# A change to a kernel

A Trainium2 kernel in raw Bass. Each change is traced through the code before it is run; then its result is given, and at the end why.

## The inputs

From the reference program:

~~~python
D_MODEL = 1024
BATCH = 1
SEQ = 256
DEPTH = 2
GRID_W = 64
CTX_LEN = 256
HEAD_DIM = 64
ATTN_WIDTH = D_MODEL // 2
N_Q_HEADS = ATTN_WIDTH // HEAD_DIM
N_KV_HEADS = N_Q_HEADS // 4
GQA_GROUP = N_Q_HEADS // N_KV_HEADS
KV_WIDTH = N_KV_HEADS * HEAD_DIM
POOL_WINDOWS = (2, 4, 8, 16)
N_POOL_GROUPS = len(POOL_WINDOWS)
POOL_WIDTH = D_MODEL // 4
POOL_GROUP = POOL_WIDTH // N_POOL_GROUPS
N_FOURIER_GROUPS = 4
FOURIER_WIDTH = D_MODEL // 4
FOURIER_GROUP = FOURIER_WIDTH // N_FOURIER_GROUPS
MIX_WIDTH = ATTN_WIDTH + POOL_WIDTH + FOURIER_WIDTH
Q_END = ATTN_WIDTH
K_END = Q_END + KV_WIDTH
KV_END = K_END + KV_WIDTH
POOL_END = KV_END + POOL_WIDTH
IN_WIDTH = POOL_END + FOURIER_WIDTH
D_FF = -(-8 * D_MODEL // (3 * 256)) * 256
Q_BLOCK = 128
ROPE_THETA = 10000.0
EPS = 1e-6
CONV_WIDTH = 512
CONV_K = 31
N_HEADS = 8
QK_DIM = 64
V_DIM = 2 * QK_DIM
ATTN_WIDTH_2 = N_HEADS * V_DIM
QK_COLS = N_HEADS * 2 * QK_DIM
D_FF_2 = 4 * D_MODEL
ROPE_BASE = 10000.0
CONV_OFF = 0
def setup_inputs(seed=0):
    out = dict(first_inputs(seed))
    for name, value in second_inputs(seed + 1).items():
        if name != "x":
            out[name + "_2"] = value
    return out
def setup_inputs(seed=0):
    import zlib
    import numpy as np
    out = dict(_drawn_inputs(seed))
    spreads = {}
    factors = {'b_ada': 2.813,
     'g_mix': 5.12,
     'g_ffn': 3.017,
     'q_gain': 8.0,
     'k_gain': 8.0,
     'pool_scale': 7.207,
     'norm1_g_2': 8.0,
     'b_gate_2': 64.0,
     'q_norm_g_2': 28.929,
     'k_norm_g_2': 25.067,
     'lam_q_2': 3.752,
     'lam_k_2': 3.771,
     'attn_norm_g_2': 64.0,
     'b_dw_2': 64.0,
     'conv_ln_g_2': 64.0,
     'conv_ln_b_2': 64.0,
     'norm2_g_2': 6.733}
    for name, (base, spread) in spreads.items():
        noise = np.random.default_rng([zlib.crc32(name.encode()), seed]).standard_normal(out[name].shape)
        drawn = base * np.exp(spread * noise) if base else spread * noise
        out[name] = __import__('jax').numpy.asarray(drawn.astype(out[name].dtype))
    for name, factor in factors.items():
        out[name] = (out[name] * factor).astype(out[name].dtype)
    return out
~~~

## The kernel

This version passes the check below. Parts that the changes do not touch are left out, as marked.

~~~python
from contextlib import ExitStack
import numpy as np
import concourse.bass as bass
from concourse import mybir
P = 128
F32 = mybir.dt.float32
F32R = mybir.dt.float32r
ALU = mybir.AluOpType
ACT = mybir.ActivationFunctionType
AX_X = mybir.AxisListType.X
D = 1024
KD = D // P
NX = 256
NT = 512
HD = 64
FF1 = 2816
FF2 = 4096
CONV_K = 31
PAD = CONV_K // 2
EPS = 1e-6
GRID_W = 64
WINDOWS = (2, 4, 8, 16)
PPAD = 8
RAW = 4
HL = 4
AHEAD = 3
UNIT = 1024
ADA_BANKS = 3
LAYERS = 4
LAM_INIT = [0.8 - 0.6 * float(np.exp(-0.3 * i)) for i in range(2)]
class Step:
    by_k = False
    def __init__(self, kind=None, i=None, number=None, layer=None, src=None, k0=None, nk=None, n=None, role=None, m=None,
                 gain=None, func=None, dst=None, dst_free=None, other=None, free=None, gate=None, wk0=None, tile=None,
                 k=None, ready=None, mat=None, q=None, slot=None, slot_free=None, norm_done=None, block=None, item=None,
                 bank=None, half=None, which=None, stream=None, what=None, idx=None, h=None, j=None, glu=None, ev=None,
                 first=None, qslot=None, kslot=None, vslot=None, c0=None, keys=None, steps=None, units=None,
                 blocks=None, place=None, total=None, psum=None, sq=None, r=None, made=None,
                 ox=None):
        self.kind, self.i, self.number, self.layer, self.src, self.k0 = kind, i, number, layer, src, k0
        self.nk, self.n, self.role, self.m, self.gain, self.func = nk, n, role, m, gain, func
        self.dst, self.dst_free, self.other, self.free, self.gate, self.wk0 = dst, dst_free, other, free, gate, wk0
        self.tile, self.k, self.ready, self.mat, self.q, self.slot = tile, k, ready, mat, q, slot
        self.slot_free, self.norm_done, self.block, self.item, self.bank, self.half = slot_free, norm_done, block, item, bank, half
        self.which, self.stream, self.what, self.idx, self.h, self.j = which, stream, what, idx, h, j
        self.glu, self.ev, self.first, self.qslot, self.kslot, self.vslot = glu, ev, first, qslot, kslot, vslot
        self.c0, self.keys, self.steps, self.units, self.blocks, self.place = c0, keys, steps, units, blocks, place
        self.total, self.psum, self.sq, self.r, self.made, self.ox = total, psum, sq, r, made, ox
VEC = {}
def _columns():
    at = 0
    for layer in range(LAYERS):
        first = layer < 2
        names = [("b_ada", 48), ("g1", 8), ("g2", 8), ("qg", 1), ("kg", 1)]
        names += [("pscale", 2)] if first else [("b_gate", 16), ("og", 1), ("b_dw", 4), ("ln_g", 4), ("ln_b", 4), ("w_dw", 4 * CONV_K)]
        for name, n in names:
            VEC[layer, name] = (at, at + n)
            at += n
    return at
NVEC = _columns()
def hidden_groups(layer):
    n = (FF1 if layer < 2 else FF2) // P
    return [list(range(a, min(a + 8, n))) for a in range(0, n, 8)]
def plan():
    steps, raw, blocks = [], [], []
    c = {}
    counts = {}
    last = {}
    used = {}
    def signal(name, n=1):
        c[name] = c.get(name, 0) + n
        return name, c[name]
    def take(resource, slots, release):
        n = used.get(resource, 0)
        used[resource] = n + 1
        slot = n % slots
        before = last.get((resource, slot))
        last[resource, slot] = release
        return slot, before
    def use_aux(s):
        s.aux_value = signal("aux_read")[1]
        s.aux_free = ("aux_read", s.aux_value - 1)
        s.rd = after("aux_read")
    def step(kind, **kw):
        s = Step(kind=kind, i=counts.get(kind, 0), **kw)
        counts[kind] = s.i + 1
        steps.append(s)
        return s
    def after(name):
        return name, c.get(name, 0)
    def wb(layer, mat, m, src, k0, nk, n, role, **kw):
        w = len(blocks)
        s = step("wb", number=w, layer=layer, src=src, k0=k0, nk=nk, n=n, role=role, m=m, **kw)
        blocks.append((mat, m, kw.get("wk0", 0), nk))
        s.src_ready = after("act_ready" if src == "act" else "mix_ready")
        release = {"q": "out_act", "v": "out_act", "pool": "out_act", "sg": "out_act", "sig": "out_act"}.get(role, "out_dve")
        rel = signal(release)
        s.out, s.out_free = take("out", 2, rel)
        s.rel = rel
        return s
    def finish_mix(s, n=1):
        s.mix = signal("mix_ready", n)
    def qk_block(layer, mat, m, n, gain):
        s = wb(layer, mat, m, "act", 0, KD, n, "q", gain=gain)
        s.sq_free = last.get(("sq", 0))
        s.qg, s.qg_free = take("qg", 2, None)
        return s
    def rstd(k, n, ready, mat="ones", sq="sq", q=None):
        s = step("rstd", k=k, n=n, ready=ready, mat=mat, sq=sq, q=q)
        use_aux(s)
        s.y_free = last.get(("y", 0))
        s.ms_free = after("rstd_done")
        if q:
            s.block = q.layer // 2
            s.exp_free = last.get(("exp", 0))
            s.turned = signal("turn_ready")
            signal("turn_read")
        return s
    def newton(r):
        s = step("newton", r=r, n=r.n)
        r.done = signal("rstd_done")
        last[r.sq, 0] = r.done
        return r
    def qk_norm(q):
        return rstd(HD, q.n, q.rel, "heads", q=q)
    def qk_finish(r, dst, slot, dst_free):
        q = r.q
        step("turn", q=q, block=q.layer // 2)
        newton(r)
        s = step("rope", q=q, n=q.n, dst=dst, slot=slot, dst_free=dst_free, norm_done=r.done, block=q.layer // 2)
        s.done = signal("qk_ready")
        last["qg", q.qg] = s.done
        last["y", 0] = s.done
        return s
    def scores(item):
        item.sc = signal("score_exp")
        _, item.sc_free = take("sc", 1, item.sc)
        last["exp", 0] = item.sc
        item.turn_free = after("turn_read")
        item.e, item.e_free = take("e", 2, None)
        item.s_done = signal("scores_done")
        last["qT", item.qslot] = item.s_done
        step("S", item=item)
    def normalize(item):
        item.p_ready = signal("p_ready")
        step("N", item=item)
    def turn_probs(item):
        s = step("T", item=item)
        s.pt = []
        for h in range(2 if item.first else 1):
            ev = signal("pt_read")
            pt, free = take("pt", 2 if item.first else 1, ev)
            pts, pts_free = take("pts", 2, None)
            s.pt.append(Step(bank=pt, free=free, ev=ev, slot=pts, slot_free=pts_free))
        last["e", item.e] = s.pt[-1].ev
        item.pt = s.pt
    def values(item):
        s = step("PV", item=item)
        item.pv_done = signal("pv_done")
        for p in item.pt:
            last["pts", p.slot] = item.pv_done
        s.pv_free = last.get(("pv", 0))
    def outputs(item):
        s = step("O", item=item)
        if item.first:
            s.hi = signal("lin_hi")
        else:
            s.o_free = last.get(("o", item.oslot))
        last["pv", 0] = signal("mix_ready") if item.first else signal("o_ready")
        item.o_done = last["pv", 0]
    def attend(items, fills):
        nonlocal before
        n = 2 * len(items)
        for j, item in enumerate(items):
            part = lambda k: [g for a in fills[k * len(fills) // n:(k + 1) * len(fills) // n] for g in [a()]]
            if before:
                turn_probs(before)
            scores(item)
            part(2 * j)
            normalize(item)
            if before:
                values(before)
            part(2 * j + 1)
            if before:
                outputs(before)
            before = item
    before = None
    def attend_last():
        nonlocal before
        turn_probs(before)
        values(before)
        outputs(before)
        before = None
    def transpose(src, made, v_slot, v_free):
        s = step("tt", src=src, n=made.n, ready=made.rel, slot=v_slot, slot_free=v_free)
        s.ev = signal("pt_read")
        s.pt, s.pt_free = take("pt", 2 if made.layer < 2 else 1, s.ev)
        last[src, 0] = s.ev
        return s
    def ada(layer, bank, half, k, psum="sc"):
        s = step("ada", layer=layer, bank=bank, half=half, k=k, psum=psum)
        s.used = signal("ada_used")
        raw.append(("ada", s))
        if (half, k) == (0, 0):
            s.sc_free = last.get(("sc", 0)) if psum == "sc" else last.get(("pt", 1))
        if (half, k) == (1, KD - 1):
            s.mods = signal("mods_read")
            last[("sc", 0) if psum == "sc" else ("pt", 1)] = s.mods
            signal("mods_ready")
        return s
    def ada_list(layer, banks=range(ADA_BANKS)):
        return [(layer, b, h, k) for b in banks for h in range(2) for k in range(KD)]
    def norm_square(m, n, ready):
        s = step("nacc", m=m, n=n, ready=ready)
        s.sq_done = signal("square_done")
        if m:
            s.acc = signal("square_added")
            s.qg, s.qg_free = take("qg", 2, s.acc)
        else:
            s.sq_free = last.get(("sq", 0))
        return s
# ... lines 222 to 234 left out
    def resid(layer, mat, m, k0, nk, n, gate, squares=False, **kw):
        s = wb(layer, mat, m, "mix", k0, nk, n, "resid", gate=gate, **kw)
        s.mods = ("mods_ready", layer * ADA_BANKS + (2 if gate == 16 else 3))
        return s
    def spread(main, fill):
        n = len(main)
        done = 0
        for j, f in enumerate(main):
            f()
            upto = (j + 1) * len(fill) // n
            for g in fill[done:upto]:
                g()
            done = upto
    def ffn(layer, n, fill, next_n):
        first = layer < 2
        todo = []
        groups = hidden_groups(layer)
        state = {}
        def up(g, j, tile, half):
            def go():
                if first:
                    if half == 0:
                        s = wb(layer, "w_gate", tile, "act", 0, KD, n, "sg", func=ACT.Silu)
                        s.qg, s.qg_free = take("sgl", 2, None)
                        state["sg"] = s
                        return
                    s = wb(layer, "w_up", tile, "act", 0, KD, n, "hid")
                    s.other = state["sg"]
                    last["sgl", s.other.qg] = s.rel
                else:
                    s = wb(layer, "w_mlp1", tile, "act", 0, KD, n, "sqr")
                    s.relu = signal("relu_done")
                    s.sg, s.sg_free = take("sgl", 2, s.rel)
                s.hf, s.hf_free = take("hf", 2, None)
                s.j = j
                s.mix_free = ("wb_done", state["down_end"]) if "down_end" in state else None
                s.mix_free = s.mix_free or ("wb_done", state.get("w_out_end", 0))
                s.hi = signal("hid_hi")
                finish_mix(s)
                last["hf", s.hf] = s.mix
            return go
        def down(g, m):
            def go():
                k0 = groups[g][0]
                s = resid(layer, "w_down", m, 0, len(groups[g]), n, 40, wk0=k0)
                s.by_k = True
                if m == KD - 1:
                    state["down_end"] = len(blocks)
                if g == len(groups) - 1 and next_n:
                    norm_square(m, next_n, s.rel)
            return go
        state["w_out_end"] = len(blocks)
        for g, tiles in enumerate(groups):
            for j, t in enumerate(tiles):
                todo.append(up(g, j, t, 0))
                if first:
                    todo.append(up(g, j, t, 1))
            todo += [down(g, m) for m in range(KD)]
        spread(todo, [lambda a=a: ada(*a) for a in fill])
    def q_items(first, qslot, kslot, vslot, tile, context, ready):
        out = []
        for stream in range(2 if context else 1):
            for qt in range(2):
                c0 = stream * NX + qt * P
                keys = (NX, NT) if stream else (0, NT)
                out.append(Step(first=first, qslot=qslot, kslot=kslot, vslot=vslot, tile=tile, c0=c0,
                                           keys=keys, ready=ready))
        return out
    def layer_first(layer, ada_head=()):
        both = layer == 0
# ... lines 305 to 309 left out
        held = {}
        def block(name, *args):
            def go():
                held[name] = qk_block(layer, *args) if name[0] in "kq" else w(*args[:-1], **args[-1])
            return go
        def turn_norm(name):
            def go():
                held[name, "r"] = qk_norm(held[name])
            return go
        def finish(name, dst, slot):
            def go():
                held[name, "done"] = qk_finish(held[name, "r"], dst, slot, last.get((dst, slot))).done
            return go
        four = [None, None]
        def four_block(i):
            def go():
                four[i] = w("w_fr", i, n, "v", dst="ff", dst_free=last.get(("ff", 0)))
            return go
        def four_transpose(i):
            def go():
                four[i].t = transpose("ff", four[i], ("ft", 0), last.get(("ft", 0)))
            return go
        def four_tokens(i, stream):
            def go():
                s = step("dft", stream=stream, ready=four[i].t.ev, free=last.get(("uc", 0)) if stream == 0 else None)
                use_aux(s)
                last["ft", 0] = s.rd
                four[i].u = s.rd
            return go
        def four_channels(i):
            def go():
                s = step("dfc", n=n, ready=four[i].u, free=last.get(("fd", 0)))
                use_aux(s)
                last["uc", 0] = s.rd
                four[i].f = s.rd
            return go
        made = {}
        def mix_linear(kind, i):
            def go():
                s = step("lin", what=kind, idx=i, n=n, ready=four[i].f if kind == "w_four" else made["windows"].done)
                s.layer = layer
                use_aux(s)
                s.hf, s.hf_free = take("lf", 1, None)
                s.hi = signal("lin_hi")
                s.tile = (4 if kind == "w_pool" else 6) + i
                if kind == "w_pool":
                    last["pd", 0] = s.rd
                else:
                    last["fd", 0] = s.rd
                made[kind, i] = s
            return go
        def mix_low(kind, i):
            def go():
                s = step("linlo", made=made[kind, i])
                finish_mix(s)
                last["lf", 0] = s.mix
            return go
        def pool_block(i):
            def go():
                made["pool", i] = w("w_pl", i, n, "pool", dst_free=last.get(("pu", 0)))
            return go
        def windows():
            pw = step("windows", n=n, ready=made["pool", 1].rel, free=last.get(("pd", 0)))
            pw.done = signal("windows_done")
            last["pu", 0] = pw.done
            made["windows"] = pw
        def v_turn():
            held["vt"] = transpose("vf", held["v"], ("v", 0), last.get(("v", 0))).ev
        head = [block("k", "w_k", 0, NT, "kg"),
                block("v", "w_v", 0, NT, "v", dict(dst="vf", dst_free=last.get(("vf", 0)))),
                turn_norm("k"), pool_block(0), v_turn, finish("k", "kT", 0), pool_block(1),
                block("q0", "w_q", 0, n, "qg"), windows, four_block(0), turn_norm("q0"), four_transpose(0), finish("q0", "qT", 0)]
        spread(head, ada_head)
        streams = range(2 if both else 1)
        work = [four_tokens(0, st) for st in streams] + [four_channels(0), mix_linear("w_four", 0), four_block(1),
                mix_low("w_four", 0), four_transpose(1)] + [four_tokens(1, st) for st in streams]
        work += [four_channels(1), mix_linear("w_four", 1), mix_linear("w_pool", 0)]
        work = work[:-1] + [mix_low("w_four", 1)] + work[-1:] + [mix_low("w_pool", 0), mix_linear("w_pool", 1), mix_low("w_pool", 1)]
        per = -(-len(work) // 4)
# ... lines 389 to 403 left out
    def layer_second(layer, ada_head=()):
        both = layer == 2
        n = NT if both else NX
        norm(layer, 1, NT)
        w = lambda mat, m, n, role, **kw: wb(layer, mat, m, "act", 0, KD, n, role, **kw)
        glu = []
        for t in range(4):
            g = w("w_cg", t, n, "sg", func=ACT.Sigmoid)
            g.qg, g.qg_free = take("sgl", 2, None)
            a = w("w_ca", t, n, "glu", other=g, free=last.get(("cz", 0)))
            last["sgl", g.qg] = a.rel
            glu.append(a)
        taps = [(t,) for t in range(CONV_K)]
        state = {"tap": 0}
        def conv_tap():
            if state["tap"] < CONV_K:
                s = step("tap", j=state["tap"], n=n, layer=layer, glu=glu[-1].rel)
                s.done = signal("tap_done", 4)
                state["tap"] += 1
        def conv_norm():
            s = step("lnm", n=n, layer=layer)
            s.sq_free = last.get(("sq", 0))
            s.sum = signal("ln_sum")
            s.taps = after("tap_done")
            use_aux(s)
            s.sqs = signal("ln_sq", 4)
            s.vs = signal("ln_sum")
            s.qg_free = [last.get(("qg", 0)), last.get(("qg", 1))]
            r = newton(rstd(512, n, s.vs))
            s = step("lnx", n=n, layer=layer, norm_done=r.done)
            s.x0 = c.get("ln_x", 0)
            signal("ln_x", 4)
            s.h0 = c.get("ln_h", 0)
            signal("ln_h", 4)
            finish_mix(s, 4)
            last["y", 0] = s.mix
            last["qg", 0] = last["qg", 1] = s.mix
        def gated(mat, gate_tile, m, k0, nk, role):
            g = w("w_gt", gate_tile, n, "sig", tile=gate_tile)
            g.qg, g.qg_free = take("qg", 2, None)
            y = wb(layer, mat, m, "mix", k0, nk, n, role, other=g)
            if role == "yattn":
                y.done = signal("s_done")
            last["qg", g.qg] = y.rel
        held = {}
        def head_work(h):
            def k_block():
                held["k", h] = qk_block(layer, "w_k", h, NT, "kg")
            def v_block():
                held["v", h] = w("w_v", h, NT, "v", dst="vf", dst_free=last.get(("vf", 0)))
            def q_block():
                held["q", h] = qk_block(layer, "w_q", h, n, "qg")
            def k_norm():
                held["k", h] = qk_norm(held["k", h])
            def q_norm():
                held["q", h] = qk_norm(held["q", h])
            def k_done():
                held["kr", h] = qk_finish(held["k", h], "kT", h % 2, last.get(("kT", h % 2)))
            def v_turn():
                held["vt", h] = transpose("vf", held["v", h], ("v", h % 2), last.get(("v", h % 2)))
            def q_done():
                held["qr", h] = qk_finish(held["q", h], "qT", h % 2, last.get(("qT", h % 2)))
            return [k_block, v_block, k_norm, v_turn, k_done, q_block, q_norm, q_done]
        def out_norm(h):
            def square():
                s = step("osq", n=n, slot=h % 2)
                s.ready = held["o", h]
                s.sq_free = last.get(("sqo", 0))
                s.done = signal("o_squared")
                held["os", h] = s.done
            def total():
                held["or", h] = rstd(P, n, held["os", h], sq="sqo")
            def scale():
                r = newton(held["or", h])
                s = step("ox", n=n, h=h, norm_done=r.done, layer=layer, slot=h % 2)
                s.x = signal("ox_ready")
                s.hi = signal("ox_hi")
                last["y", 0] = s.x
                s.mix_free = None if h < 4 else ("wb_done", state["yconv_end"])
                held["ox", h] = s
            def low():
                s = step("oxlo", ox=held["ox", h])
                finish_mix(s)
                last["o", h % 2] = s.mix
            return [square, total, scale, low]
        def tapped(fills):
            return [g for f in fills for g in (f, conv_tap)]
        ada_left = [lambda a=a: ada(*a, psum="pt") for a in ada_head]
        for f in head_work(0):
            f()
            conv_tap()
        for h in range(8):
            if h == 4:
                while state["tap"] < CONV_K:
                    conv_tap()
                conv_norm()
                for m in range(KD):
                    gated("w_conv_out", m, m, 4, 4, "yconv")
                state["yconv_end"] = len(blocks)
            its = q_items(False, h % 2, h % 2, h % 2, h, both, (held["kr", h].done, held["qr", h].done, held["vt", h].ev))
            for it in its:
                it.layer = layer
                it.oslot = h % 2
            def mark(h=h):
                held["o", h - 1] = after("o_ready")
            nxt = head_work(h + 1) if h < 7 else [lambda: None] * 8
            k_block, v_block, k_norm, v_turn, k_done, q_block, q_norm, q_done = nxt
            old = out_norm(h - 1) if h else [lambda: None] * 4
            fills = [[k_block], [v_block, k_norm, k_done]]
            late = [[old[0], q_block], [old[1], v_turn, old[2]], [q_norm], [old[3]], [q_done], []]
            if len(its) == 2:
                late = [[old[0], q_block, old[1], v_turn], [old[2], q_norm, old[3], q_done]]
            groups = fills + late
            ada_now = ada_left[:48 // 3] if h < 3 else []
            ada_left = ada_left[len(ada_now):]
            for j, g in enumerate(groups):
                g.append(conv_tap)
                a, b = j * len(ada_now) // len(groups), (j + 1) * len(ada_now) // len(groups)
                g += ada_now[a:b]
                if g[0] not in (k_block,):
                    g.append(conv_tap)
                if j == 2 and h:
                    g.insert(0, mark)
            attend(its, [lambda g=g: [f() for f in g] for g in groups])
            last["kT", h % 2] = after("scores_done")
            last["v", h % 2] = ("pv_done", c.get("pv_done", 0) + 1)
        attend_last()
        held["o", 7] = after("o_ready")
        for f in out_norm(7):
# ... lines 533 to 565 left out
    def split_upto(n):
        nonlocal w_at
        while w_at < min(n, len(blocks)):
            stream.append(("w", w_at))
            w_at += 1
# ... lines 571 to 592 left out
    return Step(steps=steps, units=units, blocks=blocks, place=place, total=c)
PLAN = plan()
def build(nc, xin, ctx2, vec, cvec, lamv, wsmall, const, stream, out):
    plan_ = PLAN
    steps, blocks, place = plan_.steps, plan_.blocks, plan_.place
    raw_entries = [e for e in plan_.units if e[0] != "ctx2"]
    with ExitStack() as ctx:
        def sb(name, shape, dt=F32):
            return ctx.enter_context(nc.sbuf_tensor(name, shape, dt))
        def bank(name):
            return ctx.enter_context(nc.psum_tensor(name, [P, 512], F32))
# ... lines 604 to 609 left out
        w_hi = sb("w_hi", [P, HL, UNIT], F32R)
        w_lo = sb("w_lo", [P, HL, UNIT], F32R)
# ... lines 612 to 627 left out
        sq = sb("sq", [P, NT])
# ... lines 629 to 637 left out
        outb = [bank("out0"), bank("out1")]
# ... lines 639 to 643 left out
        def part(n):
            at[0] += n
            return consts[:, at[0] - n:at[0]]
        ident, ones, heads = part(P), part(P), part(P)
# ... lines 648 to 667 left out
        sq_o = spare[:, 0:NT]
        o_rows = [o_t[:, :], spare[:, NT:2 * NT]]
        ada_turn = stage[:, 4336:4848]
        turned = scb[1][:, 0:NX]
        def col(layer, name, j=0, n=1):
            a = VEC[layer, name][0] + j
            return vecs[:, a:a + n]
# ... lines 675 to 679 left out
        S = {n: ctx.enter_context(nc.semaphore(n)) for n in names}
        landed = [ctx.enter_context(nc.semaphore(f"landed{j}")) for j in range(RAW)]
        block = ctx.enter_context(nc.Block())
        def wait(eng, what):
            if what is not None and what[1] > 0:
                eng.wait_ge(S[what[0]], what[1])
        def wait_landed(eng, r):
            eng.wait_ge(landed[r % RAW], 16 * (r // RAW + 1))
        def halves(n):
            return range(n // NX)
        last_block = len(blocks)
        @block.sync
        def _(sp):
# ... lines 693 to 697 left out
            for kind, what in plan_.units:
# ... lines 699 to 706 left out
                if r >= RAW:
                    before = raw_entries[r - RAW]
                    if before[0] == "w":
                        sp.wait_ge(S["lo_ready"], before[1] + 1)
                    else:
                        sp.wait_ge(S["ada_used"], before[1].used[1])
# ... lines 713 to 717 left out
            for s in steps[-KD:]:
                wait(sp, s.rel)
                sp.dma_start(out[s.m * P:(s.m + 1) * P, :], x[:, s.m, 0:NX]).then_inc(S["stored"], 16)
            sp.wait_ge(S["stored"], 16 * KD)
        @block.tensor
        def _(pe):
            seen = {"act": 0, "mix": 0}
            def need(src, name, value):
                if value > seen[src]:
                    seen[src] = value
                    pe.wait_ge(S[name], value)
            for s in steps:
                if s.kind == "lam":
                    pe.wait_ge(S["const_in"], 16)
                    pe.wait_ge(S["lam_ready"], 1)
                    nc.tensor.matmul(pvb[:, 0:4], ones[0:HD, :], lam_prod[:, :], start=True, stop=True).then_inc(S["lam_ready"], 1)
                elif s.kind == "ada":
                    if (s.half, s.k) == (0, 0):
# ... lines 736 to 740 left out
                    ada_bank = scb[0] if s.psum == "sc" else ptb[1]
                    u = raw[:, s.r % RAW, :].rearrange("p (m q j) -> p q m j", q=4, j=32)
                    for q in range(4):
                        ins = nc.tensor.matmul(ada_bank[32 * q:32 * q + 2, s.half * NX:(s.half + 1) * NX],
                                               cv[:, s.layer // 2, s.k, :], u[:, q], start=(s.k == 0), stop=(s.k == KD - 1))
                    ins.then_inc(S["ada_used"], 1)
                elif s.kind == "wb":
                    hi, lo = (act_hi, act_lo) if s.src == "act" else (mix_hi, mix_lo)
                    slot = s.number % HL
                    wait(pe, s.out_free)
                    pe.wait_ge(S["lo_ready"], s.number + 1)
                    ps = outb[s.out][:, 0:s.n]
                    name, ready = s.src_ready
                    in_order = s.src == "act" or s.by_k
                    for k in range(s.nk):
                        need(s.src, name, ready - s.nk + k + 1 if in_order else ready)
                        wl = w_lo[:, slot, k * P:(k + 1) * P]
                        wh = w_hi[:, slot, k * P:(k + 1) * P]
                        xh = hi[:, s.k0 + k, 0:s.n]
                        nc.tensor.matmul(ps, wl, xh, start=(k == 0), stop=False)
                        nc.tensor.matmul(ps, wh, lo[:, s.k0 + k, 0:s.n], start=False, stop=False)
                        ins = nc.tensor.matmul(ps, wh, xh, start=False, stop=(k == s.nk - 1))
                    ins.then_inc(S["wb_done"], 1)
                elif s.kind == "rstd":
                    wait(pe, s.ready)
                    wait(pe, s.aux_free)
                    m = heads if s.mat == "heads" else ones
                    squares = sq if s.sq == "sq" else sq_o
                    nc.tensor.matmul(aux[:, 0:s.n], m, squares[:, 0:s.n], start=True, stop=True).then_inc(S["aux_ready"], 1)
                    if s.q:
                        wait(pe, s.exp_free)
                        nc.tensor.matmul(turned, swap[s.block], qg[:, s.q.qg, 0:NX], start=True, stop=True)\
                            .then_inc(S["turn_ready"], 1)
                elif s.kind == "tt":
                    src = vf if s.src == "vf" else f_in
                    wait(pe, s.ready)
                    wait(pe, s.pt_free)
                    for t in range(s.n // P):
# ... lines 779 to 805 left out
                elif s.kind == "S":
# ... lines 807 to 809 left out
                    wait(pe, it.sc_free)
                    wait(pe, it.turn_free)
                    a, b = it.keys
                    for h in range(2):
# ... lines 814 to 839 left out
                elif s.kind == "lnm":
                    pe.wait_ge(S["ln_sum"], s.sum[1])
                    wait(pe, s.aux_free)
                    nc.tensor.matmul(aux[:, 0:s.n], ones, sq[:, 0:s.n], start=True, stop=True).then_inc(S["aux_ready"], 1)
        @block.scalar
        def _(act):
            chain = [0]
            tables = [None]
            def exp_tables():
                if tables[0] != "exp":
                    nc.scalar.preload_act_table_set("natural_log_exp_and_others")
                    tables[0] = "exp"
            def link(ins):
                chain[0] += 1
                ins.then_inc(S["act_seq"], 1)
                act.wait_ge(S["act_seq"], chain[0])
            def split_hi(number):
                if number >= last_block:
                    return
                wait_landed(act, place[number])
                if number >= HL:
                    act.wait_ge(S["wb_done"], number - HL + 1)
                n = blocks[number][3] * P
                nc.scalar.copy(w_hi[:, number % HL, 0:n], raw[:, place[number] % RAW, 0:n]).then_inc(S["hi_ready"], 1)
            act.wait_ge(S["vec_in"], 48)
            nc.scalar.activation(cv[:, :, :, :], cv[:, :, :, :], ACT.Silu).then_inc(S["silu_ready"], 1)
            for s in steps:
# ... lines 867 to 872 left out
                elif s.kind == "wb":
                    split_hi(s.number + AHEAD)
                    ps = outb[s.out][:, 0:s.n]
                    if s.role == "q":
                        wait(act, s.sq_free)
                        wait(act, s.qg_free)
                        act.wait_ge(S["wb_done"], s.number + 1)
                        nc.scalar.activation(sq[:, 0:s.n], ps, ACT.Square)
                        nc.scalar.activation(qg[:, s.qg, 0:s.n], ps, ACT.Copy, scale=col(s.layer, s.gain)).then_inc(S["out_act"], 1)
                    elif s.role == "v":
                        wait(act, s.dst_free)
                        act.wait_ge(S["wb_done"], s.number + 1)
                        dst = vf if s.dst == "vf" else f_in
                        nc.scalar.copy(dst[:, 0:s.n], ps).then_inc(S["out_act"], 1)
                    elif s.role == "pool":
                        wait(act, s.dst_free)
                        act.wait_ge(S["wb_done"], s.number + 1)
                        nc.scalar.copy(p_in[:, s.m, 0:s.n // NX, PPAD:PPAD + NX],
                                       ps.rearrange("p (s n) -> p s n", n=NX)).then_inc(S["out_act"], 1)
                    elif s.role == "sg":
                        wait(act, s.qg_free)
                        act.wait_ge(S["wb_done"], s.number + 1)
                        tables[0] = None
                        nc.scalar.activation(e_t[:, s.qg, 0:s.n], ps, s.func).then_inc(S["out_act"], 1)
                    elif s.role == "sig":
                        wait(act, s.qg_free)
                        act.wait_ge(S["wb_done"], s.number + 1)
                        tables[0] = None
                        nc.scalar.activation(qg[:, s.qg, 0:s.n], ps, ACT.Sigmoid, bias=col(s.layer, "b_gate", s.tile))\
                            .then_inc(S["out_act"], 1)
                    elif s.role == "hid":
                        act.wait_ge(S["out_dve"], s.rel[1])
                        wait(act, s.mix_free)
                        nc.scalar.copy(mix_hi[:, s.j, 0:s.n], e_t[:, 2 + s.hf, 0:s.n]).then_inc(S["hid_hi"], 1)
                    elif s.role == "sqr":
                        wait(act, s.sg_free)
                        act.wait_ge(S["wb_done"], s.number + 1)
                        nc.scalar.activation(e_t[:, s.sg, 0:s.n], ps, ACT.Relu).then_inc(S["relu_done"], 1)
                        act.wait_ge(S["out_dve"], s.rel[1])
                        wait(act, s.mix_free)
                        nc.scalar.copy(mix_hi[:, s.j, 0:s.n], e_t[:, 2 + s.hf, 0:s.n]).then_inc(S["hid_hi"], 1)
                elif s.kind == "nacc":
# ... lines 915 to 920 left out
                    if s.m:
                        wait(act, s.qg_free)
                        nc.scalar.activation(qg[:, s.qg, 0:s.n], x[:, s.m, 0:s.n], ACT.Square).then_inc(S["square_done"], 1)
                    else:
                        wait(act, s.sq_free)
                        nc.scalar.activation(sq[:, 0:s.n], x[:, s.m, 0:s.n], ACT.Square).then_inc(S["square_done"], 1)
                elif s.kind == "rstd":
                    act.wait_ge(S["aux_read"], s.aux_value)
# ... lines 929 to 932 left out
                    squares = sq if s.sq == "sq" else sq_o
                    nc.scalar.activation(squares[:, 0:s.n], rs[:, 0:s.n], ACT.Square).then_inc(S["guess_ready"], 1)
                elif s.kind == "nx":
                    wait(act, s.mods)
# ... lines 937 to 977 left out
                    it = s.item
                    act.wait_ge(S["pv_done"], it.pv_done[1])
                    nc.scalar.copy(mix_hi[:, it.tile, it.c0:it.c0 + P], pvb[:, 0:P]).then_inc(S["lin_hi"], 1)
                elif s.kind == "osq":
                    wait(act, s.ready)
                    wait(act, s.sq_free)
                    nc.scalar.activation(sq_o[:, 0:s.n], o_rows[s.slot][:, 0:s.n], ACT.Square).then_inc(S["o_squared"], 1)
                elif s.kind == "ox":
                    act.wait_ge(S["ox_ready"], s.x[1])
                    wait(act, s.mix_free)
                    nc.scalar.activation(mix_hi[:, s.h, 0:s.n], o_rows[s.slot][:, 0:s.n], ACT.Copy, scale=col(s.layer, "og")).then_inc(S["ox_hi"], 1)
                elif s.kind == "lnm":
                    act.wait_ge(S["aux_read"], s.aux_value)
                    for f in s.qg_free:
                        wait(act, f)
                    for t, dst in enumerate((sq, qg[:, 0, :], qg[:, 1, :], ms)):
                        nc.scalar.activation(dst[:, 0:s.n], z_sum[:, t, 0:s.n], ACT.Square).then_inc(S["ln_sq"], 1)
                elif s.kind == "lnx":
                    for t in range(4):
# ... lines 997 to 1009 left out
            def link(ins):
                chain[0] += 1
                ins.then_inc(S["pool_seq"], 1)
                pool.wait_ge(S["pool_seq"], chain[0])
# ... lines 1014 to 1042 left out
            def link(ins):
                chain[0] += 1
                ins.then_inc(S["dve_seq"], 1)
                dve.wait_ge(S["dve_seq"], chain[0])
            def split_lo(number):
                if number >= last_block:
                    return
                dve.wait_ge(S["hi_ready"], number + 1)
                n = blocks[number][3] * P
                nc.vector.tensor_tensor(w_lo[:, number % HL, 0:n], raw[:, place[number] % RAW, 0:n],
                                        w_hi[:, number % HL, 0:n].bitcast(F32), ALU.subtract).then_inc(S["lo_ready"], 1)
            def hidden_lo():
                if held:
                    s = held.pop()
                    dve.wait_ge(S["hid_hi"], s.hi[1])
                    nc.vector.tensor_tensor(mix_lo[:, s.j, 0:s.n], e_t[:, 2 + s.hf, 0:s.n],
                                            mix_hi[:, s.j, 0:s.n].bitcast(F32), ALU.subtract).then_inc(S["mix_ready"], 1)
# ... lines 1060 to 1152 left out
                        nc.vector.tensor_tensor(turn[:, :], rope_s[s.block], turned, ALU.mult).then_inc(S["turn_read"], 1)
# ... lines 1154 to 1160 left out
                    def xn(m):
                        nc.vector.tensor_tensor(e_t[:, m % 2, 0:s.n], x[:, m, 0:s.n], rs[:, 0:s.n], ALU.mult).then_inc(S["xn_ready"], 1)
                    def lo(m):
                        dve.wait_ge(S["xh_ready"], s.h0 + m + 1)
                        nc.vector.tensor_tensor(act_lo[:, m, 0:s.n], e_t[:, m % 2, 0:s.n], act_hi[:, m, 0:s.n].bitcast(F32),
                                                ALU.subtract).then_inc(S["act_ready"], 1)
# ... lines 1167 to 1282 left out
                    def zn(t):
                        nc.vector.tensor_tensor(qg[:, t % 2, 0:s.n], z_sum[:, t, 0:s.n], rs[:, 0:s.n], ALU.mult).then_inc(S["ln_x"], 1)
                    def zlo(t):
                        dve.wait_ge(S["ln_h"], s.h0 + t + 1)
                        nc.vector.tensor_tensor(mix_lo[:, 4 + t, 0:s.n], qg[:, t % 2, 0:s.n],
                                                mix_hi[:, 4 + t, 0:s.n].bitcast(F32), ALU.subtract).then_inc(S["mix_ready"], 1)
# ... lines 1289 to 1309 left out
        elif mat in ("w_k", "w_v", "w_pl", "w_fr"):
# ... lines 1311 to 1324 left out
        if mat in at:
# ... lines 1326 to 1335 left out
    for kind, what in PLAN.units:
# ... lines 1337 to 1345 left out
def constants():
# ... lines 1347 to 1364 left out
    both = np.concatenate([np.cos(turn), np.sin(turn)], axis=1)
# ... lines 1366 to 1368 left out
    scale = 1 / np.sqrt(NX * HD)
    parts += [np.tile(np.cos(turn) * scale, (2, 1)), np.tile(-np.sin(turn) * scale, (2, 1))]
# ... lines 1371 to 1374 left out
    parts.append(np.repeat(counts, HD, axis=0).reshape(2, P, NX).transpose(1, 0, 2).reshape(P, -1))
    return np.ascontiguousarray(np.concatenate([a.astype(f) for a in parts], axis=1))
def pack_vectors(inputs):
    out = np.zeros((P, NVEC), np.float32)
    def put(layer, name, a):
        c0, c1 = VEC[layer, name]
        out[:, c0:c1] = a
    for layer in range(LAYERS):
        i = layer % 2
        tiles = lambda a: a.reshape(-1, P).T
        if layer < 2:
# ... lines 1386 to 1388 left out
            put(layer, "qg", np.tile(inputs["q_gain"][i], 2)[:, None])
            put(layer, "kg", np.tile(inputs["k_gain"][i], 2)[:, None])
            put(layer, "pscale", tiles(inputs["pool_scale"][i]))
        else:
# ... lines 1393 to 1395 left out
            put(layer, "qg", np.tile(inputs["q_norm_g_2"][i], 2)[:, None])
            put(layer, "kg", np.tile(inputs["k_norm_g_2"][i], 2)[:, None])
# ... lines 1398 to 1420 left out
def kernel(**inputs):
    import concourse.bacc as bacc
    from concourse.bass_utils import run_bass_kernel_spmd
    inputs = {k: np.asarray(v) for k, v in inputs.items()}
    arrays = layouts(inputs)
    nc = bacc.Bacc("TRN2", target_bir_lowering=False, num_devices=1)
    aps = [nc.dram_tensor(n, a.shape, mybir.dt.from_np(a.dtype), kind="ExternalInput").ap() for n, a in arrays.items()]
    out = nc.dram_tensor("out", (D, NX), F32, kind="ExternalOutput").ap()
    build(nc, *aps, out)
    r = run_bass_kernel_spmd(nc, [arrays], core_ids=[0])
    return np.ascontiguousarray(r.results[0]["out"].T)[None]
~~~

## The check

Each version is built for the chip and then run in the instruction-level simulator with its race detector on. The run must end, and the outputs must be finite and agree with the reference within bounds. A version can fail by a data race, a semaphore race, a deadlock, NaN or inf, wrong values, a read of memory that it has not written, or a refusal by the build. The simulator fills memory that was never written with NaN and refuses most reads of bytes that still belong to an earlier tile.

## Change 1, to the kernel above

~~~diff
--- before.py
+++ after.py
@@ -97,12 +97,15 @@
         rel = signal(release)
         s.out, s.out_free = take("out", 2, rel)
         s.rel = rel
+        s.mate = None
         return s
+    def together(a, b):
+        a.mate, b.mate = b, a
     def finish_mix(s, n=1):
         s.mix = signal("mix_ready", n)
-    def qk_block(layer, mat, m, n, gain):
-        s = wb(layer, mat, m, "act", 0, KD, n, "q", gain=gain)
-        s.sq_free = last.get(("sq", 0))
+    def qk_block(layer, mat, m, n, gain, sq="sq"):
+        s = wb(layer, mat, m, "act", 0, KD, n, "q", gain=gain, sq=sq)
+        s.sq_free = last.get((sq, 0))
         s.qg, s.qg_free = take("qg", 2, None)
         return s
     def rstd(k, n, ready, mat="ones", sq="sq", q=None):
@@ -113,6 +116,7 @@
         if q:
             s.block = q.layer // 2
             s.exp_free = last.get(("exp", 0))
+            s.turn_free = after("turn_read")
             s.turned = signal("turn_ready")
             signal("turn_read")
         return s
@@ -122,7 +126,7 @@
         last[r.sq, 0] = r.done
         return r
     def qk_norm(q):
-        return rstd(HD, q.n, q.rel, "heads", q=q)
+        return rstd(HD, q.n, q.rel, "heads", sq=q.sq, q=q)
     def qk_finish(r, dst, slot, dst_free):
         q = r.q
         step("turn", q=q, block=q.layer // 2)
@@ -290,7 +294,11 @@
                 if first:
                     todo.append(up(g, j, t, 1))
             todo += [down(g, m) for m in range(KD)]
-        spread(todo, [lambda a=a: ada(*a) for a in fill])
+        todo[0]()
+        a = steps[-1]
+        todo[1]()
+        together(a, steps[-1])
+        spread(todo[2:], [lambda a=a: ada(*a) for a in fill])
     def q_items(first, qslot, kslot, vslot, tile, context, ready):
         out = []
         for stream in range(2 if context else 1):
@@ -379,7 +387,10 @@
                 block("v", "w_v", 0, NT, "v", dict(dst="vf", dst_free=last.get(("vf", 0)))),
                 turn_norm("k"), pool_block(0), v_turn, finish("k", "kT", 0), pool_block(1),
                 block("q0", "w_q", 0, n, "qg"), windows, four_block(0), turn_norm("q0"), four_transpose(0), finish("q0", "qT", 0)]
-        spread(head, ada_head)
+        head[0]()
+        head[1]()
+        together(held["k"], held["v"])
+        spread(head[2:], ada_head)
         streams = range(2 if both else 1)
         work = [four_tokens(0, st) for st in streams] + [four_channels(0), mix_linear("w_four", 0), four_block(1),
                 mix_low("w_four", 0), four_transpose(1)] + [four_tokens(1, st) for st in streams]
@@ -411,6 +422,8 @@
             g = w("w_cg", t, n, "sg", func=ACT.Sigmoid)
             g.qg, g.qg_free = take("sgl", 2, None)
             a = w("w_ca", t, n, "glu", other=g, free=last.get(("cz", 0)))
+            if t == 0:
+                together(g, a)
             last["sgl", g.qg] = a.rel
             glu.append(a)
         taps = [(t,) for t in range(CONV_K)]
@@ -448,7 +461,7 @@
         held = {}
         def head_work(h):
             def k_block():
-                held["k", h] = qk_block(layer, "w_k", h, NT, "kg")
+                held["k", h] = qk_block(layer, "w_k", h, NT, "kg", sq="sqo")
             def v_block():
                 held["v", h] = w("w_v", h, NT, "v", dst="vf", dst_free=last.get(("vf", 0)))
             def q_block():
@@ -463,16 +476,16 @@
                 held["vt", h] = transpose("vf", held["v", h], ("v", h % 2), last.get(("v", h % 2)))
             def q_done():
                 held["qr", h] = qk_finish(held["q", h], "qT", h % 2, last.get(("qT", h % 2)))
-            return [k_block, v_block, k_norm, v_turn, k_done, q_block, q_norm, q_done]
+            return [q_block, k_block, q_norm, q_done, v_block, k_norm, k_done, v_turn]
         def out_norm(h):
             def square():
                 s = step("osq", n=n, slot=h % 2)
                 s.ready = held["o", h]
-                s.sq_free = last.get(("sqo", 0))
+                s.sq_free = last.get(("sq", 0))
                 s.done = signal("o_squared")
                 held["os", h] = s.done
             def total():
-                held["or", h] = rstd(P, n, held["os", h], sq="sqo")
+                held["or", h] = rstd(P, n, held["os", h])
             def scale():
                 r = newton(held["or", h])
                 s = step("ox", n=n, h=h, norm_done=r.done, layer=layer, slot=h % 2)
@@ -486,8 +499,11 @@
                 finish_mix(s)
                 last["o", h % 2] = s.mix
             return [square, total, scale, low]
-        def tapped(fills):
-            return [g for f in fills for g in (f, conv_tap)]
+        def gated_conv(m):
+            def go():
+                gated("w_conv_out", m, m, 4, 4, "yconv")
+                state["yconv_end"] = len(blocks)
+            return go
         ada_left = [lambda a=a: ada(*a, psum="pt") for a in ada_head]
         for f in head_work(0):
             f()
@@ -497,33 +513,33 @@
                 while state["tap"] < CONV_K:
                     conv_tap()
                 conv_norm()
-                for m in range(KD):
-                    gated("w_conv_out", m, m, 4, 4, "yconv")
-                state["yconv_end"] = len(blocks)
             its = q_items(False, h % 2, h % 2, h % 2, h, both, (held["kr", h].done, held["qr", h].done, held["vt", h].ev))
             for it in its:
                 it.layer = layer
                 it.oslot = h % 2
             def mark(h=h):
                 held["o", h - 1] = after("o_ready")
-            nxt = head_work(h + 1) if h < 7 else [lambda: None] * 8
-            k_block, v_block, k_norm, v_turn, k_done, q_block, q_norm, q_done = nxt
-            old = out_norm(h - 1) if h else [lambda: None] * 4
-            fills = [[k_block], [v_block, k_norm, k_done]]
-            late = [[old[0], q_block], [old[1], v_turn, old[2]], [q_norm], [old[3]], [q_done], []]
-            if len(its) == 2:
-                late = [[old[0], q_block, old[1], v_turn], [old[2], q_norm, old[3], q_done]]
-            groups = fills + late
-            ada_now = ada_left[:48 // 3] if h < 3 else []
+            q_block, k_block, q_norm, q_done, v_block, k_norm, k_done, v_turn = head_work(h + 1) if h < 7 else [lambda: None] * 8
+            square, total, scale, low = out_norm(h - 1) if h else [lambda: None] * 4
+            mark = mark if h else lambda: None
+            if both:
+                groups = [[q_block], [], [mark, q_norm, k_block, q_done], [square], [k_norm, v_block, k_done],
+                          [total, v_turn], [scale], [low]]
+            else:
+                groups = [[q_block], [k_block, q_norm, q_done], [mark, k_norm, square, v_block, k_done],
+                          [total, v_turn, scale, low]]
+            if h == 4:
+                late = groups[-4:] if both else groups[-2:]
+                for m in range(KD):
+                    late[m * len(late) // KD].append(gated_conv(m))
+            ada_now = ada_left[:12]
             ada_left = ada_left[len(ada_now):]
             for j, g in enumerate(groups):
+                if not both:
+                    g.insert(len(g) // 2, conv_tap)
                 g.append(conv_tap)
                 a, b = j * len(ada_now) // len(groups), (j + 1) * len(ada_now) // len(groups)
                 g += ada_now[a:b]
-                if g[0] not in (k_block,):
-                    g.append(conv_tap)
-                if j == 2 and h:
-                    g.insert(0, mark)
             attend(its, [lambda g=g: [f() for f in g] for g in groups])
             last["kT", h % 2] = after("scores_done")
             last["v", h % 2] = ("pv_done", c.get("pv_done", 0) + 1)
@@ -744,23 +760,28 @@
                         ins = nc.tensor.matmul(ada_bank[32 * q:32 * q + 2, s.half * NX:(s.half + 1) * NX],
                                                cv[:, s.layer // 2, s.k, :], u[:, q], start=(s.k == 0), stop=(s.k == KD - 1))
                     ins.then_inc(S["ada_used"], 1)
-                elif s.kind == "wb":
+                elif s.kind == "wb" and (s.mate is None or s.number < s.mate.number):
                     hi, lo = (act_hi, act_lo) if s.src == "act" else (mix_hi, mix_lo)
-                    slot = s.number % HL
-                    wait(pe, s.out_free)
-                    pe.wait_ge(S["lo_ready"], s.number + 1)
-                    ps = outb[s.out][:, 0:s.n]
+                    group = [s] if s.mate is None else [s, s.mate]
+                    for g in group:
+                        wait(pe, g.out_free)
+                    pe.wait_ge(S["lo_ready"], group[-1].number + 1)
                     name, ready = s.src_ready
                     in_order = s.src == "act" or s.by_k
                     for k in range(s.nk):
                         need(s.src, name, ready - s.nk + k + 1 if in_order else ready)
-                        wl = w_lo[:, slot, k * P:(k + 1) * P]
-                        wh = w_hi[:, slot, k * P:(k + 1) * P]
                         xh = hi[:, s.k0 + k, 0:s.n]
-                        nc.tensor.matmul(ps, wl, xh, start=(k == 0), stop=False)
-                        nc.tensor.matmul(ps, wh, lo[:, s.k0 + k, 0:s.n], start=False, stop=False)
-                        ins = nc.tensor.matmul(ps, wh, xh, start=False, stop=(k == s.nk - 1))
-                    ins.then_inc(S["wb_done"], 1)
+                        xl = lo[:, s.k0 + k, 0:s.n]
+                        for g in group:
+                            assert g.n <= s.n and g.nk == s.nk
+                            ps = outb[g.out][:, 0:g.n]
+                            wl = w_lo[:, g.number % HL, k * P:(k + 1) * P]
+                            wh = w_hi[:, g.number % HL, k * P:(k + 1) * P]
+                            nc.tensor.matmul(ps, wl, xh, start=(k == 0), stop=False)
+                            nc.tensor.matmul(ps, wh, xl, start=False, stop=False)
+                            ins = nc.tensor.matmul(ps, wh, xh, start=False, stop=(k == s.nk - 1))
+                            if k == s.nk - 1:
+                                ins.then_inc(S["wb_done"], 1)
                 elif s.kind == "rstd":
                     wait(pe, s.ready)
                     wait(pe, s.aux_free)
@@ -769,6 +790,7 @@
                     nc.tensor.matmul(aux[:, 0:s.n], m, squares[:, 0:s.n], start=True, stop=True).then_inc(S["aux_ready"], 1)
                     if s.q:
                         wait(pe, s.exp_free)
+                        wait(pe, s.turn_free)
                         nc.tensor.matmul(turned, swap[s.block], qg[:, s.q.qg, 0:NX], start=True, stop=True)\
                             .then_inc(S["turn_ready"], 1)
                 elif s.kind == "tt":
@@ -877,7 +899,7 @@
                         wait(act, s.sq_free)
                         wait(act, s.qg_free)
                         act.wait_ge(S["wb_done"], s.number + 1)
-                        nc.scalar.activation(sq[:, 0:s.n], ps, ACT.Square)
+                        nc.scalar.activation((sq if s.sq == "sq" else sq_o)[:, 0:s.n], ps, ACT.Square)
                         nc.scalar.activation(qg[:, s.qg, 0:s.n], ps, ACT.Copy, scale=col(s.layer, s.gain)).then_inc(S["out_act"], 1)
                     elif s.role == "v":
                         wait(act, s.dst_free)
@@ -981,7 +1003,7 @@
                 elif s.kind == "osq":
                     wait(act, s.ready)
                     wait(act, s.sq_free)
-                    nc.scalar.activation(sq_o[:, 0:s.n], o_rows[s.slot][:, 0:s.n], ACT.Square).then_inc(S["o_squared"], 1)
+                    nc.scalar.activation(sq[:, 0:s.n], o_rows[s.slot][:, 0:s.n], ACT.Square).then_inc(S["o_squared"], 1)
                 elif s.kind == "ox":
                     act.wait_ge(S["ox_ready"], s.x[1])
                     wait(act, s.mix_free)
~~~

### Trace

1. Hunks in order.
- `wb` gains `s.mate`; `together` links two blocks.
- `qk_block` takes `sq`, so Q/K squares may go to `sq` or `sq_o`.
- `rstd` gains `turn_free`; `qk_norm` forwards `q.sq`.
- `ffn`: first two up blocks paired, ada spread over `todo[2:]`.
- `layer_first`: K and V blocks paired.
- `layer_second`: first gate/glu pair joined; K squares move to `sq_o`, output-norm squares to `sq`; `head_work` reordered; `w_conv_out` blocks move into the late groups of head 4; ada is 12 per head.
- PE: a pair runs at its first member, k by k, in both `outb` banks; the turn matmul waits for `turn_free`.
- ACT: `q` and `osq` choose the new square buffers.

2. Does a pair get both weight slots? Take blocks a and a+1. PE waits `lo_ready` a+2. `split_hi(s.number + AHEAD)` gives block a+1 at step a-2, where it waits `wb_done` >= a+1-4+1 = a-2. This was done earlier on PE. At step a ACT splits a+3 and waits `wb_done` >= a, block a-1. The slots of a..a+3 are four different ones mod 4, so a+3 overwrites only a-1. The DVE's `split_lo` calls per step are in omitted lines; `split_lo` itself waits only on `hi_ready`. For blocks 0 and 1 the initial splits are omitted too.

3. Are banks and counts right? `take("out", 2, rel)` gives adjacent blocks different banks. `for g in group: wait(pe, g.out_free)` waits on the releases of a-2 and a-1, both from earlier steps, so no wait refers to the pair itself. Each bank holds one accumulation group, with `start` at k=0. On k = 7 `wb_done` rises first for a, then for a+1; the Trainium skill states that matmuls complete in program order. ACT's `s.number + 1` waits therefore keep their meaning. The second member matches no PE branch and is skipped.

4. Are the members adjacent and alike? FFN: `todo[0]`, `todo[1]` are gate and up of tile 0, or two `w_mlp1` tiles; n is equal and nk=8. K/V: both NT and nk=8; `held["k"]` is still the block, since `turn_norm` stores under `("k","r")`. Glu: g then a, same n. No step lies between any pair, and both read `act` with the same `act_ready` target. The assert holds. `s.func` and `s.other` are unaffected.

5. Can FFN or glu pairs overwrite `e_t` too early? ACT writes `e_t[:, 0]` after `wb_done` a+1. That needs all eight `act_ready` increments, each made by the DVE subtract that read `e_t`. Closed by `need(...)` at k=7.

6. Does shared `sq` get a stale `sq_free`? `last[r.sq, 0]` is set only at `newton`, so a second user must be created after that. Four items, middle head h=2: `q_block` takes the done value of the last scale; `q_norm`, `k_block`, `q_done` set it; `square` reads that; `k_norm`, `k_done` work on `sqo`; `total`, `scale` set it again. Two items: `q_block`; `k_block, q_norm, q_done`; `mark, k_norm, square, v_block, k_done`; `total, v_turn, scale, low`. Here `square` falls inside K's norm, but K is in `sq_o`. Head 0 runs q, k, q_norm, q_done, v, k_norm, k_done, v_turn, also clean. Head 4: `conv_norm` follows scale of head 2 and precedes `q_block` of head 5. No stale value arises.

7. Is the one `aux`/`ms`/`y` chain kept strict? Every `rstd` is followed by its own `newton` before the next `rstd` in both orders: q, k, out. `y` is released by rope or `ox` before the next. At `conv_norm`, ACT writes `ms` after only the `qg_free` waits, while scale of head 2 is now later than both ropes. Could its newton still read `ms`? ACT's own earlier `ox` step waits `ox_ready`, which follows that newton in the plan's DVE order. This is closed by `act.wait_ge(S["ox_ready"], s.x[1])`, so far as the omitted DVE newton body uses its chain.

8. `qg`, two slots: q and k are live together, both released at `q_done`, `k_done`. Is a third taken meanwhile? `gated_conv` is appended after `k_done` in groups[-4] (both) or groups[-2], and each gated pair releases its slot before the next. `conv_norm` finds both released. Nothing is lost to `None`.

9. `turned` in `scb[1]`: q's matmul, DVE `turn`, then k's matmul. The new `turn_free` is `after("turn_read")` before its own signal, hence the previous read; scores wait on `it.turn_free`. Could it deadlock? With four items `q_norm`/`q_done` sit in part(2), after S and before N; with two items k's pair does. PE waits for `exp_free`, that item's `score_exp`. Were the exp issued only at ACT's N, DVE would wait at `turn` and never reach N. The plan signals `score_exp` and `scores_done` with step S; the ACT and DVE bodies for S and N are omitted, so this remains an unseen point, not a finding.

10. `mark`: with both, part(1) precedes `outputs(before)` and mark is in part(2). `o_ready` then includes the last item of head h-1 and not an item of h. With two items mark is also in part(2). `square` always follows it. `o_free` for head h's first item is `low` of head h-2, made in iteration h-1. In order.

11. `kT`, `qT`, `v`: head h+1's writes use slot (h+1)%2. Its last releases were recorded after head h-1; the `pv_done`+1 value is reached by `values(before)` at j=0, before `v_turn` in part(5) or part(3). `vf` is released by `transpose` before the next `v_block`.

12. Conv output: `mix_hi[:, 4:8]` must survive until eight `yconv` blocks finish. The late indices are 0,0,1,1,2,2,3,3 (both) or 0,0,0,0,1,1,1,1, all within head 4. Head 4's iteration scales head 3, tile 3. Head 5's iteration scales head 4 into tile 4, with `("wb_done", state["yconv_end"])` then final. No overwrite.

13. Ada: 12 × 4 = 48 entries, all before head 4. Banks complete at entries 16, 32, 48. `ptb[1]` is idle in second layers because `pt` there has one slot, so an accumulation crossing a head is undisturbed. Placement of raw units is in omitted lines.

14. First `sq_o` use now comes in head 0, before any `sqo` release exists. `spare` is defined in omitted lines; the printed aliases are `sq_o` at 0:NT and `o_rows[1]` at NT:2NT, disjoint. Taps already ran beside both in earlier heads. PE and ACT both choose `sq_o` from `s.sq`, so the reader matches the writer.

15. Weighing: no printed line shows a fault. The riskiest access is output-norm squares sharing `sq` with Q squares; it closes with `last[r.sq, 0] = r.done` preceding every new `sq_free`. The leftover doubt is the turn matmul between S and N, and the omitted alias of `spare`. The forecast is a pass.

Verdict before the run: it passes the check (chance of passing: 80 in 100).

### Result

The version passed the check.

## Why change 1 passed

A near version failed with a data race:

~~~text
PsumBankConflict: PSUM bank conflict (core 0): PE WRITE(sc1) and the earlier DVE READ(sc1) both use PSUM bank 3, partitions 0-31, and nothing orders them: the earlier instruction is DVE instruction #816 and engine PE is only synchronized with DVE instructions through #815.
Prior Instruction I-21834 : DVE TensorTensor wait:S[turn_ready]>=11 out=[dt.float32@turn_set:[[256, 128], [1, 256]]] in=[dt.float32@consts_set+1408:[[3328, 128], [1, 256]], dt.float32@sc1_set:[[512, 128], [1, 256]]] op=AluOpType.mult  update:S[turn_read]++1
[cut]
~~~

From that version to this one:

~~~diff
--- before.py
+++ after.py
@@ -117,4 +117,5 @@
             s.block = q.layer // 2
             s.exp_free = last.get(("exp", 0))
+            s.turn_free = after("turn_read")
             s.turned = signal("turn_ready")
             signal("turn_read")
@@ -790,4 +791,5 @@
                     if s.q:
                         wait(pe, s.exp_free)
+                        wait(pe, s.turn_free)
                         nc.tensor.matmul(turned, swap[s.block], qg[:, s.q.qg, 0:NX], start=True, stop=True)\
                             .then_inc(S["turn_ready"], 1)
~~~

The weak place is `turned`, that is `scb[1][:, 0:NX]`, in the new head order. Q and K each write it with a turn matmul, and the DVE reads it with the product that increments `turn_read`.

In the kernel before the change `head_work(0)` ran K fully before `q_block`. Q's Square waited for `sq_free`, K's `rstd_done`, whose newton step follows K's turn on the DVE. The matmul behind `q.rel` was therefore ordered after that read. The change squares K into `sq_o` and puts `k_block` before `q_norm`, so `k.rel` no longer implies that Q's turn was read. `aux_free` covers only Q's `aux` read, which likely precedes the turn read. In later heads a `scores` step with `item.turn_free` lies between the two.

`s.turn_free = after("turn_read")`, taken before the step's own signal, and `wait(pe, s.turn_free)` close this. Without them the run reported PE writing `sc1` against DVE #816 reading it, ordered only through #815. The wait `turn_ready>=11` likely marks layer 2, head 0, Q, if each first layer makes five turns; part of `layer_first` is left out.

The deciding rule, a reader and a later writer of one PSUM bank and quadrant on two engines need an order, comes from the message and from the PSUM page of the Trainium skill, which says the chip does not arbitrate.

The trace in hindsight. Step 9 holds the deciding line: `turn_free` is "the previous read". It does not say where that wait is needed, namely head 0, where no `scores` step lies between the Q and K turns.
Step 7 is false in "after only the `qg_free` waits": the `lnm` branch first executes `act.wait_ge(S["aux_read"], s.aux_value)`.
Step 15 ranks the shared `sq` as riskiest; the near version's failure was on `turned`.
Steps 2, 7, 9, 13 and 14 leaned on left-out lines. The pass settles in the simulator the deadlock doubt of step 9, the raw placement of step 13 and the `spare` alias of step 14.

To carry over. When a change gives one of two producers its own scratch buffer and reorders them, list what the old buffer's release wait also ordered, here the reads of another shared PSUM region, and check that a direct wait replaces it at the first head as well.
